# A change to a kernel

A Trainium2 kernel in raw Bass. Each change is traced through the code before it is run; then its result is given, and at the end why.

## The inputs

From the reference program:

~~~python
D_MODEL = 1024
BATCH = 1
SEQ = 256
DEPTH = 1
N_MEM = 256
EPS = 1e-6
NEG = -1e30
A_HEADS = 16
A_HEAD_DIM = 64
A_WIDTH = A_HEADS * A_HEAD_DIM
MOBA_BLOCK = 256
MOBA_TOPK = 3
MOBA_Q_CHUNK = 32
ROPE_THETA = 10000.0
B_HEADS = 8
B_KEY_DIM = 128
B_VAL_DIM = D_MODEL // B_HEADS
B_KEY_WIDTH = B_HEADS * B_KEY_DIM
B_VAL_WIDTH = B_HEADS * B_VAL_DIM
HGRN_CHUNK = 64
X_HEADS = 4
X_HEAD_DIM = D_MODEL // X_HEADS
FFN_HIDDEN = ((8 * D_MODEL + 3 * 256 - 1) // (3 * 256)) * 256
IN_WIDTHS = (A_WIDTH, A_WIDTH, A_WIDTH, B_KEY_WIDTH, B_KEY_WIDTH, B_VAL_WIDTH, B_VAL_WIDTH, D_MODEL, D_MODEL)
IN_WIDTH = A_WIDTH * 3 + B_KEY_WIDTH * 2 + B_VAL_WIDTH * 2 + D_MODEL * 2
DEPTH_2 = 2
CTX_LEN = 256
GRID_W = 64
N_MIXERS = 2
N_LAYERS_A = (DEPTH_2 + 1) // 2
N_LAYERS_B = DEPTH_2 // 2
BRANCH_WIDTH = D_MODEL
DA_HEAD_DIM = 64
DA_HEADS = BRANCH_WIDTH // (2 * DA_HEAD_DIM)
DA_QK_WIDTH = DA_HEADS * 2 * DA_HEAD_DIM
DA_IN_WIDTH = 2 * DA_QK_WIDTH + 2 * BRANCH_WIDTH
def setup_inputs(seed=0):
    out = dict(first_inputs(seed))
    for name, value in second_inputs(seed + 1).items():
        if name != "x":
            out[name + "_2"] = value
    return out
def setup_inputs(seed=0):
    import zlib
    import numpy as np
    out = dict(_drawn_inputs(seed))
    spreads = {}
    factors = {'norm_mix_g': 5.298,
     'hgrn_lb_logits': 2.695,
     'hgrn_norm_g': 7.691,
     'norm_x_g': 8.0,
     'norm_mem_g': 8.0,
     'norm_ffn_g': 3.948,
     'final_norm_g': 2.808,
     'ada_b_2': 2.678,
     'post_g_2': 2.721,
     'a_subln_g_2': 3.35,
     'b_qk_g_2': 8.0}
    for name, (base, spread) in spreads.items():
        noise = np.random.default_rng([zlib.crc32(name.encode()), seed]).standard_normal(out[name].shape)
        drawn = base * np.exp(spread * noise) if base else spread * noise
        out[name] = __import__('jax').numpy.asarray(drawn.astype(out[name].dtype))
    for name, factor in factors.items():
        out[name] = (out[name] * factor).astype(out[name].dtype)
    return out
~~~

## The kernel

This version passes the check below. Parts that the changes do not touch are left out, as marked.

~~~python
import math
from contextlib import ExitStack
import numpy as np
import concourse.bass as bass
from concourse import mybir
F32 = mybir.dt.float32
F32R = mybir.dt.float32r
I32 = mybir.dt.int32
U32 = mybir.dt.uint32
ALU = mybir.AluOpType
ACT = mybir.ActivationFunctionType
AX_X = mybir.AxisListType.X
P = 128
T = 256
D = 1024
DT = D // P
EPS = 1e-6
NEG = -1e30
FFN = 2816
FT = FFN // P
A_HEADS, A_HD = 16, 64
B_HEADS = 8
X_HEADS, X_HD = 4, 256
DA_HEADS, DA_HD = 8, 64
GQ_HEADS, GQ_KV, GQ_HD = 8, 2, 128
# ... lines 26 to 43 left out
def program(nc, dram, out_dram):
    ctx = ExitStack()
    with ctx:
# ... lines 47 to 60 left out
        def slab(name, i, shape, dt=F32, extra=0):
            return place(name, [P] + shape, dt, slab0 + i * SLAB + extra)
# ... lines 63 to 69 left out
        rt = ms
# ... lines 71 to 76 left out
        tab2 = place("tab2", [P, 4, T], F32, hmask_at)
        cs1 = place("cs1", [P, 2, T])
        cols = place("cols", [P, NCOLS])
        ada = place("ada", [P, 48, 2])
# ... lines 81 to 88 left out
        Q, K = slab("Q", 3, [DT, T]), slab("K", 4, [DT, T])
        V = slab("V", 5, [2, D])
        qb, fb, og = slab("qb", 6, [DT, T]), slab("fb", 7, [DT, T]), slab("og", 9, [DT, T])
# ... lines 92 to 99 left out
        KX, VX = slab("KX", 13, [DT, T]), slab("VX", 0, [2, D])
        HH, HLo = slab("HH", 7, [DT, T], F32R), slab("HLo", 8, [DT, T], F32R)
        GH, GL = slab("GH", 1, [DT, T], F32R), slab("GL", 2, [DT, T], F32R)
        hres = slab("hres", 3, [DT, T])
        NH, NL = slab("NH", 5, [DT, T], F32R), slab("NL", 6, [DT, T], F32R)
        QX = slab("QX", 7, [DT, T])
# ... lines 106 to 123 stand in the diff
        sc_bank = [psum("score0"), psum("score1")]
        pt_bank, o_bank, sum_bank = psum("pt_bank"), psum("o_bank"), psum("sum_bank")
        hg_banks = [(sc_bank[0], sc_bank[1]), (pt_bank, o_bank)]
        def sem(name):
            return ctx.enter_context(nc.semaphore(name))
# ... lines 129 to 151 left out
        transposed, pt_ready, pv_done, heads_out = (sem(n) for n in ("transposed", "pt_ready", "pv_done", "heads_out"))
        gates_ready = sem("gates_ready")
        hg_qk, hg_scored, hg_taken, hg_att, hg_pv, hg_out = (sem(n) for n in
# ... lines 155 to 163 left out
        steps = []
        tiles = []
        n_lin = [0]
        n_split = [0]
        n_ada = [0]
# ... lines 169 to 174 stand in the diff
                k = 0
                while k < kts and part != 1:
                    n = min(DT, kts - k)
                    tile = {"stage": stage, "t": tt, "k": k, "n": n, "kind": kind, "i": len(tiles)}
                    if kind == "split":
                        tile["s"] = n_split[0]
                        n_split[0] += 1
                    else:
                        tile["a"] = n_ada[0]
                        n_ada[0] += 1
                    tiles.append(tile)
                    pieces.append(tile)
                    k += n
            g = n_lin[0]
            n_lin[0] += 1
            stage_last[stage] = g
            slot = len(rot_uses)
            if evac[0] == "silu":
                rot_uses.append(("lin", g + 1))
                n_gate[0] += 1
            elif evac[0] == "zgate":
                n_z[0] += 1
                rot_uses.append(("z", n_z[0]))
            if part == 0:
                n_half[0] += 1
            pos = n_split[0]
            s = {"g": g, "pieces": pieces, "feat": feat, "op": op, "w": width, "evac": evac, "part": part,
                 "t": t, "stage": stage, "pos": pos, "kind": kind, "kts": kts, "half": n_half[0],
                 "slot": slot, "z": n_z[0], "gate": n_gate[0], "first_slot": None if feat or kind != "split" else (pos - 2) % HL}
            assert feat or (pos % 2 == 0)
# ... lines 205 to 211 stand in the diff
            n = n_norm[0]
            n_norm[0] += 1
            return {"n": n, "inv": 1.0 / n_in, "w": W}
        def new_sq(N, k, src, tts, K):
# ... lines 216 to 219 left out
        def sq_step(N, k, src, K=DT, after=None):
            s = new_sq(N, k, src, N["w"] // P, K)
            s["after"] = after
            s["pos"] = n_split[0]
            steps.append(("sq", s))
        def rt_step(N):
            steps.append(("rt", {"N": N, "n": N["n"], "tts": N["w"] // P}))
        def bc_step(N):
            N["r"] = n_bc[0]
            n_bc[0] += 1
            steps.append(("bc", {"N": N, "n": N["n"], "r": N["r"], "tts": N["w"] // P, "w": N["w"]}))
        def bc_with(N):
            lin_s = steps[-1][1]
            bc_step(N)
            lin_s["bc"] = steps.pop()[1]
        def gain_step(k, src, gain, H, L, after=None):
# ... lines 236 to 239 left out
        def shift_step(N, layer, st, src, H, L):
            first = n_op[0]
            n_op[0] += DT
            n_hi[0] += DT
            steps.append(("shift", {"N": N, "layer": layer, "st": st, "src": src, "H": H, "L": L, "op0": first,
                                    "hi0": n_hi[0] - DT, "u0": n_u[0], "pos": n_split[0]}))
            n_u[0] += DT
        def post_step(N, layer, st, y, res, k):
            n_res[0] += 1
            steps.append(("post", {"N": N, "layer": layer, "st": st, "y": y, "res": res, "k": k, "res_n": n_res[0]}))
            return n_res[0]
        lin_sq = [None]
        n_norm, n_sq, n_bc, n_op, n_hi, n_u, n_res, n_gate, n_half = ([0] for _ in range(9))
        units = []
        combos = []
        groups = []
        n_rope = [0]
        def rope_step(dst, halves, cos, sin, after_g=None, after_res=None):
            steps.append(("rope", {"r": n_rope[0], "dst": dst, "half": halves, "cos": cos, "sin": sin,
                                   "after_g": after_g, "after_res": after_res, "slot": len(rot_uses)}))
            n_rope[0] += 1
            rot_uses.append(("rope", n_rope[0]))
        def ada_some(k):
            for _ in range(k):
                if n_ada[0] < 48:
                    lin_step("ada", n_ada[0], DT, True, None, 2, "ada", "ada")
        def attention(new_units, fill):
            todo = []
            for cb in new_units:
                cb["c"] = len(combos)
                combos.append(cb)
                for u in cb["units"]:
                    u["u"] = len(units)
                    u["c"] = cb["c"]
                    units.append(u)
                cb["pvo"], cb["g0"] = len(pvs), len(groups)
                if cb["pv"]:
                    cb["o"] = len(pvs)
                    pvs.append(cb)
                    if cb["last"]:
                        cb["grp"] = len(groups)
                        groups.append(cb)
                todo.append(cb)
            for u in todo[0]["units"]:
                steps.append(("score_mm", u))
                steps.append(("score_exp", u))
            prev = None
            for j, cb in enumerate(todo):
                steps.append(("pscale", cb))
                nxt = todo[j + 1]["units"] if j + 1 < len(todo) else []
                for u in nxt:
                    steps.append(("score_mm", u))
                if prev is not None and prev["pv"]:
                    steps.append(("values", prev))
                fill()
                steps.append(("transp", cb))
                for u in nxt:
                    steps.append(("score_exp", u))
                if prev is not None and prev["pv"]:
                    steps.append(("values_out", prev))
                prev = cb
            steps.append(("values", prev))
            steps.append(("values_out", prev))
        pvs = []
        NX = new_norm(D, T)
        ops = []
# ... lines 306 to 311 left out
        def feat8(stage, op, evac, width=T, kts=DT, fill=None):
            for t in range(8):
                lin_step(stage, t, kts, True, op, width, evac)
                if fill:
                    fill(t)
# ... lines 317 to 339 left out
        def head_a(h):
# ... lines 341 to 346 left out
            vh = [V[:, i, h * 64:h * 64 + 64] for i in range(2)]
# ... lines 348 to 362 left out
        attention([head_a(h) for h in range(A_HEADS)], fill_w)
# ... lines 364 to 375 left out
        ops = []
        for k in range(DT):
            gain_step(k, memT[:, k, :], "norm_mem", MH[:, k, :], ML[:, k, :])
            ops.append(n_op[0])
        MW = operand(MH, ML, ops=ops)
        kv = [("k_x", t, ("R", KX, NM), True) for t in range(8)] + [("v_x", t, ("tok", VX, t, NM), False) for t in range(0, 8, 2)]
# ... lines 382 to 409 stand in the diff
            n_op[0] += 1
# ... lines 411 to 417 stand in the diff
                lin_step(stage, t, kts, True, op, T, ("add", hres))
                sq_step(N, t, hres[:, t, :], DT, ("g", n_lin[0] - 1))
# ... lines 420 to 435 stand in the diff
            for dv in range(2):
                for kt in range(2):
                    pv.append((dv * 256, 256, VX[:, kt, h * 256 + dv * 128:h * 256 + dv * 128 + 128],
                               (kt * 256, 256), kt == 0, kt == 1))
            return {"units": [u], "blocks": [(0, 0), (128, 256), (256, 128), (384, 384)], "out": (0, 128), "pv": pv,
# ... lines 441 to 470 stand in the diff
            lin_step("q_2", t, DT, True, W2, 2 * T, ("act", Q2))
            if t:
                rope_step(Q2[:, t - 1, 0:T], 32, tab2[:, 0, :], tab2[:, 1, :], n_lin[0] - 2)
        for t in range(8):
            lin_step("k_2", t, DT, True, W2, 2 * T, ("act", K2))
            rope_step(K2[:, t - 1, 0:T] if t else Q2[:, 7, 0:T], 32, tab2[:, 0, :], tab2[:, 1, :], n_lin[0] - 2)
# ... lines 477 to 482 left out
        def head_da(h):
            made = []
            vh = [V2[:, i, h * 128:h * 128 + 128] for i in range(4)]
            for part in range(3):
                us = []
                for s in range(2):
                    qq = Q2[64 * s:64 * s + 64, h, :]
                    kk_ = K2[64 * s:64 * s + 64, h, :]
                    if part < 2:
                        segs = [(0, 512, None)]
                        mm = [(0, 512, qq[:, part * 128:part * 128 + 128], kk_, True, True)]
                    else:
                        segs = [(0, 256, None), (256, 256, None)]
                        mm = [(i * 256, 256, qq[:, 256 + i * 128:384 + i * 128], kk_[:, 256:512], True, True)
                              for i in range(2)]
                    us.append({"segs": segs, "scale": DA_HD ** -0.5, "rt": None, "mm": mm, "need_g": stage_last["v_2"],
# ... lines 499 to 581 stand in the diff
            made = []
            for part in range(2):
                u = {"segs": [(0, 512, None)], "scale": GQ_HD ** -0.5, "need_g": stage_last["v_3"], "need_rope": roped_3,
                     "rt": rt[:, q_norms[h]["n"], part:part + 1],
# ... lines 586 to 595 stand in the diff
        heads_3 = len(groups)
        feat8("z_3", W3x, ("zgate", QB, BH, BL))
        NZ = new_norm(D, T)
        for t in range(8):
            lin_step("w_out1", t, DT, True, operand(BH, BL), T, ("act", YB))
            sq_step(NZ, t, YB[:, t, :], DT, ("g", n_lin[0] - 1))
        rt_step(NZ)
        bc_step(NZ)
        for k in range(DT):
            last_res = post_step(NZ, 1, 0, YB[:, k, :], X2, k)
        splits = [t for t in tiles if t["kind"] == "split"]
        assert n_norm[0] <= 40
        done_groups = seen_rt = seen_bc = seen_c = 0
        for kind, s in steps:
            if kind in ("sq", "sqmm", "bc") or "bc" in s:
                (s["bc"] if "bc" in s else s).update(n_rt=seen_rt, n_bc=seen_bc)
            if kind == "rt":
                s["i"] = s["N"]["rti"] = seen_rt
                seen_rt += 1
            seen_bc += kind == "bc" or "bc" in s
            seen_c += kind == "transp"
            s["combos"] = seen_c
# ... lines 618 to 624 stand in the diff
                uses = len(range(b, g + 1, NLIN))
                if uses:
                    eng.wait_ge(lin_out[b], uses)
        def lin_done(eng, s):
            if s["kind"] == "ada":
                eng.wait_ge(ada_used, s["pieces"][0]["a"] + 1)
            elif s["part"] == 0:
                eng.wait_ge(half_done, s["half"])
            else:
                eng.wait_ge(w_used, s["pos"])
        def source_ready(eng, after, first):
            if after is None:
                eng.wait_ge(x_in, 16)
            elif after == "mem":
# ... lines 639 to 646 stand in the diff
                eng.wait_ge(res_ready, after[1])
            elif after[0] == "heads":
                eng.wait_ge(heads_out, after[1])
        def half_views(i):
            grp, r = divmod(i, ROUNDS)
# ... lines 652 to 658 left out
        def landed(eng, tile):
            eng.wait_ge(w_landed[tile["i"] % RAW], 16 * (tile["i"] // RAW + 1))
        def rot_free(eng, slot):
            if slot >= 2:
                kind, n = rot_uses[slot - 2]
                if kind == "rope":
                    eng.wait_ge(roped, n)
                elif kind == "z":
                    eng.wait_ge(gate_used, n)
                else:
                    eng.wait_ge(lin_out[n % NLIN], n // NLIN + 1)
        block = ctx.enter_context(nc.Block())
        @block.sync
        def _(sp):
            sp.dma_start(cols[:, :], dram["cols"]).then_inc(cols_in, 16)
            sp.dma_start(xT[:, :, :], dram["xT"]).then_inc(x_in, 16)
            for name, dst in (("positions", rot[:, 0, 0:T].bitcast(I32)), ("ident", ident[:, :]),
                              ("ones", ones[:, :]), ("causal", causal[:, :]), ("hmask", hmask[:, :, :])):
                sp.dma_start(dst, dram[name]).then_inc(const_in, 16)
# ... lines 678 to 687 left out
                sp.dma_start(raw[:, i % RAW, 0:n], dram[tile["stage"]][tile["t"], :, tile["k"] * P:tile["k"] * P + n])\
# ... lines 689 to 692 left out
            sp.dma_start(out_dram, X2[:, :, :]).then_inc(stored, 16)
            sp.wait_ge(stored, 16)
        @block.tensor
        def _(pe):
# ... lines 697 to 706 left out
            def products(s):
# ... lines 708 to 720 left out
                if s["stage"] in ("br_attn", "wo_x"):
                    pe.wait_ge(heads_out, s["groups"])
# ... lines 723 to 729 left out
                H, L, wide = op["H"], op["L"], op["wide"]
# ... lines 731 to 740 left out
                for tile in s["pieces"]:
# ... lines 742 to 746 left out
                    for k in range(tile["n"]):
# ... lines 748 to 751 left out
                        if new:
                            pe.wait_ge(op_ready, op["ops"][kk])
# ... lines 754 to 774 left out
            def sq(s):
# ... lines 776 to 796 left out
            def score(u):
                i = u["u"]
                if i >= 2:
                    pe.wait_ge(exped, i - 1)
                if i == A_HEADS:
# ... lines 802 to 808 stand in the diff
            def transp(cb):
                c = cb["c"]
                pe.wait_ge(probs_ready, c + 1)
                if c:
                    pe.wait_ge(pt_ready, c)
                src = probs[:, cb["units"][-1]["u"] % 4, :]
# ... lines 815 to 817 left out
            def values(cb):
                pe.wait_ge(pt_ready, cb["c"] + 1)
                if cb["first"] and cb["g0"]:
                    pe.wait_ge(heads_out, cb["g0"])
# ... lines 822 to 826 left out
            def hform(s):
                i, r = s["i"], s["r"]
                pe.wait_ge(hg_qk, i + 1)
# ... lines 830 to 833 left out
                else:
                    pe.wait_ge(heads_out, att_a_groups)
                if s["grp"] == 1 and r == 1:
                    pe.wait_ge(hg_out, 2)
                banks = hg_banks[i % 2]
                for h in range(4):
                    hh = 4 * s["grp"] + h
                    qv = qk[i % 2][:, 0, h, :]
                    kv_ = kh[:, hh, :] if r < 2 else qk[i % 2][:, 1, h, :]
# ... lines 843 to 851 left out
            def hvalues(s):
                grp = s["grp"]
                after_lin(pe, stage_last["g_b"])
                pe.wait_ge(hg_taken, (grp + 1) * (LEVELS + 2))
# ... lines 856 to 872 left out
        def _(pool):
            nc.gpsimd.memset(mhalf[:, :], -0.5).then_inc(pool_const, 1)
            pool.wait_ge(pool_const, 1)
            for kind, s in steps:
# ... lines 877 to 885 left out
                if kind == "load_again":
                    pool.wait_ge(hg_out, 4)
                    pool.dma_start(hres[:, :, :], dram["xT"]).then_inc(x_again, 16)
                    pool.dma_start(tab2[:, :, :], dram["tab2"]).then_inc(tab_in, 16)
                if kind == "load_ctx":
                    pool.wait_ge(w_used, w_out_pos)
                    pool.dma_start(XC[:, :, :], dram["ctxT"]).then_inc(ctx_in, 16)
                if kind == "hform" and s["r"] >= 2:
                    i, r = s["i"], s["r"]
                    pool.wait_ge(hg_dec, s["grp"] * LEVELS + r - 1)
                    pool.wait_ge(hg_scored, i - 1)
                    half, _f, Bv, _q, kv_, _qd, kd = half_views(i)
                    w = 2 * half if i < 4 else half
                    nc.gpsimd.tensor_tensor(kd[:, :, 0:w], kv_[:, :, 0:w], Bv[:, :, 0:w], ALU.mult).then_inc(hg_k, 1)
        @block.scalar
        def _(act):
# ... lines 902 to 908 left out
            def split(upto, stream):
# ... lines 910 to 929 left out
            def square(s, src, W):
# ... lines 931 to 933 left out
                dst = sqr[:, m % 2, 0:W]
                if len(src.shape) == 3:
                    dst = dst.rearrange("p (h t) -> p h t", h=src.shape[1])
                scal.activation(dst, src, ACT.Square).then_inc(sq_ready, 1)
            def sq(s):
                source_ready(act, s["after"], s["k"] == 0)
                square(s, s["src"], s["N"]["w"])
            def linear(s):
# ... lines 942 to 947 left out
                elif ev[0] == "tok":
# ... lines 949 to 953 left out
                    else:
                        n = ev[3]["n"]
                        act.wait_ge(rt_ready, ev[3]["rti"] + 1)
                        for tt in range(2):
                            ins = scal.activation(ev[1][:, tt, cs], bank[:, tt * 2 * P:(tt + 1) * 2 * P], ACT.Copy,
                                                  scale=rt[:, n, tt:tt + 1])
# ... lines 960 to 968 left out
                elif ev[0] == "qk3":
                    lin_done(act, s)
                    square(s["sq"], bank[:, 0:W], W)
                    scal.activation(ev[1][:, t, 0:W], bank[:, 0:W], ACT.Copy, scale=col(*ev[2])).then_inc(free, 1)
# ... lines 973 to 978 left out
            def gain(s):
# ... lines 980 to 983 left out
                scal.activation(s["H"], s["src"], ACT.Copy, scale=col(s["gain"], s["k"])).then_inc(op_hi, 1)
            def shift(s):
                if s["pos"]:
                    act.wait_ge(w_used, s["pos"])
                for k in range(DT):
                    act.wait_ge(u_ready, s["u0"] + k + 1)
                    scal.activation(s["H"][:, s["st"], k, :], probs[:, k % 2, 0:T], ACT.Identity,
                                    bias=ada[:, 24 * s["layer"] + k, s["st"]:s["st"] + 1]).then_inc(op_hi, 1)
            def rope(s):
# ... lines 993 to 1002 left out
            def score(u):
# ... lines 1004 to 1007 left out
                for j, (c0, w, mask) in enumerate(u["segs"]):
                    dst = probs[:, i % 4, c0:c0 + w]
                    ins = scal.activation(dst, dst if mask is not None else sc_bank[i % 2][:, c0:c0 + w], ACT.Exp,
                                          bias=stat[:, 0, i % 4, j:j + 1],
                                          scale=u["scale"] if u["rt"] is None else stat[:, 3, i % 4, 0:1],
                                          accum_out=stat[:, 1, i % 4, j:j + 1])
                ins.then_inc(exped, 1)
            def transp(cb):
# ... lines 1016 to 1018 left out
                for src, dst, cs in cb["copies"]:
                    src = pt_bank[:, src]
                    if cs is not None:
                        dst = dst[:, cb["c"] % 2, cs]
                    else:
                        src = src.rearrange("p (a n) -> p a n", a=dst.shape[1])
                    scal.copy(dst, src).then_inc(pt_ready, 1)
            def hvalues(s):
                for j in range(2):
                    act.wait_ge(hg_pv, 2 * s["grp"] + j + 1)
                    a = 4 * s["grp"] + 2 * j
                    scal.copy(qb[:, a:a + 2, :], sc_bank[j][:, :].rearrange("p (h t) -> p h t", h=2))\
                        .then_inc(hg_out, 1)
# ... lines 1032 to 1038 left out
                        pos += tile["kind"] == "split"
# ... lines 1040 to 1045 left out
        def _(dve):
# ... lines 1047 to 1053 left out
            def split(upto, stream):
# ... lines 1055 to 1066 left out
            def setup(s):
                dve.wait_ge(const_in, 80)
                vec.tensor_scalar(lamt[:, 5:6], col("subln"), 1.0 - LAM_INIT, None, ALU.mult)
                chain(vec.tensor_copy(cs1[:, 0, :], rot[:, 0, 0:T].bitcast(I32)))
                chain(vec.tensor_scalar(rot[:, 1, 0:T], cs1[:, 0, :], col("invfreq"), None, ALU.mult))
                for j, shift in ((0, 0.25), (1, 0.0)):
                    ang, turns, dst = rot[:, 1, 0:T], rot[:, 1, T:2 * T], cs1[:, j, :]
# ... lines 1074 to 1080 left out
                    chain(vec.tensor_scalar(dst, dst, PI_F, -PI_F, ALU.min, ALU.max)) if j == 0 else \
                        vec.tensor_scalar(dst, dst, PI_F, -PI_F, ALU.min, ALU.max).then_inc(tables, 1)
# ... lines 1083 to 1096 left out
                vec.tensor_scalar(lamt[:, 4:5], lamt[:, 4:5], -LAM_INIT, None, ALU.add).then_inc(tables, 1)
            def two_parts(H, L, src):
                chain(vec.tensor_copy(H, src))
                return vec.tensor_sub(L, src, H.bitcast(F32))
            def r_of(N, w):
# ... lines 1102 to 1107 stand in the diff
                bank = lin[g % NLIN]
                free = lin_out[g % NLIN]
                if ev[0] in ("act", "tok", "qk3"):
                    return
                lin_done(dve, s)
                if ev == "ada":
                    vec.tensor_scalar(ada[:, t, :], bank[:, 0:2], col("ada_b", t), None, ALU.add).then_inc(free, 1)
                elif ev[0] == "R":
                    vec.tensor_mul(ev[1][:, t, :], bank[:, 0:W], r_of(ev[2], W)).then_inc(free, 1)
                elif ev[0] == "silu":
                    rot_free(dve, s["slot"])
                    vec.tensor_mul(rot[:, s["slot"] % 2, 0:W], bank[:, 0:W], r_of(ev[2], W)).then_inc(free, 1)
                elif ev[0] == "up":
# ... lines 1121 to 1124 left out
                    two_parts(FH[:, t, :], FL[:, t, :], r).then_inc(free, 1)
                elif ev[0] == "zgate":
                    O_, H, L = ev[1:]
# ... lines 1128 to 1130 left out
                    two_parts(H[:, t, :], L[:, t, :], r).then_inc(gate_used, 1)
# ... lines 1132 to 1146 left out
            def bc(s):
                N, w = s["N"], s["tts"]
                dve.wait_ge(rt_ready, N["rti"] + 1)
# ... lines 1150 to 1163 left out
            def gain(s):
                dve.wait_ge(op_hi, s["hi"])
                vec.scalar_tensor_tensor(s["L"], s["src"], col(s["gain"], s["k"]), s["H"].bitcast(F32), ALU.mult,
                                         ALU.subtract).then_inc(op_ready, 1)
            def shift(s):
                r = r_of(s["N"], T)
                j0, st = 24 * s["layer"], s["st"]
# ... lines 1171 to 1178 left out
                for k in range(DT + 1):
# ... lines 1180 to 1182 left out
                        vec.scalar_tensor_tensor(probs[:, k % 2, 0:T], s["src"][:, k, :], coef[:, 0, k:k + 1], r,
                                                 ALU.mult, ALU.mult).then_inc(u_ready, 1)
                    if k:
                        j = k - 1
                        dve.wait_ge(op_hi, s["hi0"] + k)
                        vec.scalar_tensor_tensor(s["L"][:, st, j, :], probs[:, j % 2, 0:T], ada[:, j0 + j, st:st + 1],
                                                 s["H"][:, st, j, :].bitcast(F32), ALU.add, ALU.subtract)\
# ... lines 1190 to 1196 stand in the diff
                    if s["res_n"] > 1:
                        dve.wait_ge(res_ready, s["res_n"] - 1)
                    dve.wait_ge(transposed, s["combos"])
                    chain(vec.tensor_mul(coef[:, 1, :], ada[:, j0 + 16:j0 + 24, st], colr(f"post{s['layer']}")))
                u = probs[:, 2 + k % 2, 0:T]
                chain(vec.scalar_tensor_tensor(u, s["y"], coef[:, 1, k:k + 1], r, ALU.mult, ALU.mult))
                vec.tensor_add(s["res"][:, k, :], s["res"][:, k, :], u).then_inc(res_ready, 1)
            def final(s):
# ... lines 1205 to 1207 left out
                vec.scalar_tensor_tensor(X2[:, k, :], hres[:, k, :], col("final", k), r_of(s["N"], T), ALU.mult,
                                         ALU.mult).then_inc(res_ready, 1)
            def headn(s):
                w = s["N"]["w"]
                r = r_of(s["N"], w)
                if s["gain"] is None:
# ... lines 1214 to 1220 stand in the diff
            def hgate(s):
                pr = s["pr"]
                r = r_of(s["N"], 512)
                dve.wait_ge(hg_out, 4)
                for j in range(2):
                    h = 2 * pr + j
# ... lines 1227 to 1231 left out
                two_parts(HH[:, two, :], HLo[:, two, :], qb[:, two, :]).then_inc(op_ready, 1)
            def rope(s):
# ... lines 1234 to 1237 left out
                vec.tensor_mul(s["dst"], s["dst"], s["cos"])
                chain(vec.tensor_mul(r, r, s["sin"]))
                vec.tensor_add(s["dst"], s["dst"], r).then_inc(roped, 1)
            def score(u):
# ... lines 1242 to 1245 left out
                for j, (c0, w, mask) in enumerate(u["segs"]):
                    src = sc_bank[i % 2][:, c0:c0 + w]
# ... lines 1248 to 1256 left out
                if u["rt"] is None:
                    vec.tensor_scalar(m, m, -u["scale"], None, ALU.mult).then_inc(maxed, 1)
                else:
                    dve.wait_ge(rt_ready, seen_rt_q)
                    vec.tensor_scalar(stat[:, 3, i % 4, 0:1], u["rt"], u["scale"], None, ALU.mult)
                    vec.tensor_scalar(m, m, -u["scale"], u["rt"], ALU.mult, ALU.mult).then_inc(maxed, 1)
# ... lines 1263 to 1283 left out
            def values(cb):
# ... lines 1285 to 1288 left out
                if ev[0] == "split":
# ... lines 1290 to 1294 left out
                    ins.then_inc(heads_out, 1)
                else:
                    vec.tensor_copy(ev[1], o_bank[:, 0:ev[2]]).then_inc(heads_out, 1)
            def hprep(s):
# ... lines 1299 to 1304 left out
            def hform(s):
                i, r, grp = s["i"], s["r"], s["grp"]
# ... lines 1307 to 1309 left out
                if i == 1:
                    after_lin(dve, g_br_attn)
                sc = P ** -0.5
                if r == 0:
                    vec.tensor_scalar(qk[i % 2][:, 0, :, :], qb[:, hs, :], sc, None, ALU.mult).then_inc(hg_qk, 1)
                    if i:
                        dve.wait_ge(hg_k, key_rounds(i))
                    chain(vec.tensor_copy(decF[:, :, :], fb[:, hs, :]))
                    chain(vec.memset(decB[:, :, :], 1.0))
                    return
                half, Fv, Bv, qv, kv_, qd, _kd = half_views(i)
                lo = 0 if i < 4 or r == 1 else half
                vec.scalar_tensor_tensor(qd[:, :, lo:2 * half], qv[:, :, lo:2 * half], sc, Fv[:, :, lo:2 * half],
                                         ALU.mult, ALU.mult).then_inc(hg_qk, 1)
# ... lines 1324 to 1331 left out
                dve.wait_ge(hg_qk, i + 1)
                vec.tensor_mul(Fv[:, :, half:2 * half], Fv[:, :, half:2 * half], end1).then_inc(hg_dec, 1)
                dve.wait_ge(hg_dec, grp * LEVELS + r)
            def htake(s):
                i, r, grp = s["i"], s["r"], s["grp"]
# ... lines 1337 to 1351 left out
                                                  banks[j][:, :].rearrange("p (a n) -> p a n", n=P))
                    else:
                        ins = vec.tensor_copy(probs[:, 2, 2 * j * P:(2 * j + 2) * P].rearrange("p (a n) -> p a n", n=P),
                                              banks[j][:, :].rearrange("p (a n) -> p a n", n=2 * P)[:, :, 0:P])
# ... lines 1356 to 1362 stand in the diff
                    for tile in s["pieces"]:
                        split(pos + LOOK, tile["i"])
                        pos += tile["kind"] == "split"
                        stream = tile["i"] + 1
# ... lines 1367 to 1375 left out
def constants():
# ... lines 1377 to 1387 left out
    tok = np.arange(T)
# ... lines 1389 to 1431 left out
    arrays["ada"] = np.concatenate([tiled(a["ada_w_2"][i]) for i in range(2)])
# ... lines 1433 to 1440 left out
~~~

## The check

Each version is built for the chip and then run in the instruction-level simulator with its race detector on. The run must end, and the outputs must be finite and agree with the reference within bounds. A version can fail by a data race, a semaphore race, a deadlock, NaN or inf, wrong values, a read of memory that it has not written, or a refusal by the build. The simulator fills memory that was never written with NaN and refuses most reads of bytes that still belong to an earlier tile.

## Change 1, to the kernel above

~~~diff
--- before.py
+++ after.py
@@ -106,18 +106,18 @@
         CH, CL = slab("CH", 8, [DT, T], F32R), slab("CL", 9, [DT, T], F32R)
         FH, FL = slab("FH", 7, [FT, T], F32R), slab("FL", 10, [FT, T], F32R)
         X2, XC = slab("X2", 0, [DT, T]), slab("XC", 1, [DT, T])
-        WH, WL = slab("WH", 6, [2, DT, T], F32R), slab("WL", 8, [2, DT, T], F32R)
-        wideT = slab("wideT", 4, [2, 4, 512])
-        Q2, K2 = slab("Q2", 10, [DT, 2 * T]), slab("K2", 12, [DT, 2 * T])
-        V2 = slab("V2", 2, [4, D])
-        ZH, ZL = slab("ZH", 12, [DT, 2 * T], F32R), slab("ZL", 2, [DT, 2 * T], F32R)
-        Y2 = slab("Y2", 6, [DT, 2 * T])
+        WH, WL = slab("WH", 12, [2, DT, T], F32R), slab("WL", 3, [2, DT, T], F32R)
+        wideT = [slab("wideT0", 2, [4, 512]), slab("wideT1", 5, [4, 512])]
+        Q2, K2 = slab("Q2", 10, [DT, 2 * T]), slab("K2", 8, [DT, 2 * T])
+        V2 = slab("V2", 6, [4, D])
+        ZH, ZL = slab("ZH", 8, [DT, 2 * T], F32R), slab("ZL", 6, [DT, 2 * T], F32R)
+        Y2 = slab("Y2", 12, [DT, 2 * T])
         QB = slab("QB", 10, [DT, T])
         KB = slab("KB", 11, [GQ_KV, 2 * T])
         VB = slab("VB", 11, [4, GQ_KV * GQ_HD], F32, SLAB // 2)
-        BH, BL = slab("BH", 12, [DT, T], F32R), slab("BL", 13, [DT, T], F32R)
-        YB = slab("YB", 6, [DT, T])
-        W3H, W3L = slab("W3H", 2, [2, DT, T], F32R), slab("W3L", 8, [2, DT, T], F32R)
+        BH, BL = slab("BH", 8, [DT, T], F32R), slab("BL", 9, [DT, T], F32R)
+        YB = slab("YB", 12, [DT, T])
+        W3H, W3L = slab("W3H", 6, [2, DT, T], F32R), slab("W3L", 3, [2, DT, T], F32R)
         def psum(name):
             return ctx.enter_context(nc.psum_tensor(name, [P, 512], F32))
         lin = [psum(f"lin{i}") for i in range(NLIN)]
@@ -169,6 +169,12 @@
         n_z = [0]
         rot_uses = []
         stage_last = {}
+        lin_of = {}
+        pending = []
+        defer = [False]
+        def evac_pending():
+            while pending:
+                steps.append(("evac", pending.pop(0)))
         def lin_step(stage, t, kts, feat, op, width, evac, kind="split", part=None):
             pieces = []
             for tt in ([t] if feat else [t, t + 1]):
@@ -205,7 +211,11 @@
             if evac[0] == "qk3":
                 s["sq"] = new_sq(evac[3], 0, None, width // P, 1)
                 lin_sq[0] = s["sq"]
+            s["later"] = defer[0]
             steps.append(("lin", s))
+            lin_of[stage, t] = g
+            if defer[0]:
+                pending.append(s)
         def operand(H, L, wide=False, ops=None):
             return {"H": H, "L": L, "wide": wide, "ops": ops}
         def new_norm(n_in, W):
@@ -382,28 +392,37 @@
         ROUNDS = LEVELS + 2
         def hform(i):
             steps.append(("hform", {"grp": i // ROUNDS, "r": i % ROUNDS, "i": i}))
+        def hg_norm(pr):
+            N = new_norm(P, 512)
+            sq_step(N, 0, qb[:, 2 * pr:2 * pr + 2, :], 1, ("hg", 2 * (pr // 2) + 2))
+            hg_norms.append(N)
+            rt_step(N)
+        hg_norms = []
+        defer[0] = True
         hform(0)
         for i in range(2 * ROUNDS):
             if i + 1 < 2 * ROUNDS:
                 hform(i + 1)
+            steps.append(("htake", {"grp": i // ROUNDS, "r": i % ROUNDS, "i": i}))
+            evac_pending()
             if kv:
                 n, t, ev, feat = kv.pop(0)
                 lin_step(n, t, DT, feat, MW, T, ev)
                 if n == "k_x" and t == 0:
                     bc_with(NM)
+                ada_some(1)
             else:
                 ada_some(2)
-            steps.append(("htake", {"grp": i // ROUNDS, "r": i % ROUNDS, "i": i}))
             if i % ROUNDS == ROUNDS - 1:
                 steps.append(("hvalues", {"grp": i // ROUNDS}))
+            if i in (ROUNDS, ROUNDS + 1):
+                hg_norm(i - ROUNDS)
+        evac_pending()
+        defer[0] = False
         steps.append(("load_again", {}))
-        hg_norms = []
-        for pr in range(4):
-            N = new_norm(P, 512)
-            sq_step(N, 0, qb[:, 2 * pr:2 * pr + 2, :], 1, "hg")
-            hg_norms.append(N)
-            rt_step(N)
-            ada_some(1)
+        hg_norm(2)
+        hg_norm(3)
+        ada_some(6)
         ops = []
         for pr, N in enumerate(hg_norms):
             bc_step(N)
@@ -411,7 +430,7 @@
             steps.append(("hgate", {"N": N, "pr": pr}))
             ops += [n_op[0]] * 2
         feat8("br_hgrn", operand(HH, HLo, ops=ops), ("gate_b", None))
-        def residual(stage, op, kts, gain, H, L, W2=None):
+        def residual(stage, op, kts, gain, H, L, beside=None):
             N = new_norm(D, T)
             ops = []
             for t in range(8):
@@ -420,16 +439,22 @@
                 if gain:
                     gain_step(t, hres[:, t, :], gain, H[:, t, :], L[:, t, :], ("g", n_lin[0] - 1))
                     ops.append(n_op[0])
+                if t == 0 and beside:
+                    beside()
             rt_step(N)
+            ada_some(3 if gain else 0)
             return N, operand(H, L, ops=ops) if gain else None
         N3, op3 = residual("w_out", operand(GH, GL), DT, "norm_x", NH, NL)
         steps.append(("load_ctx", {}))
-        for t in range(8):
-            lin_step("q_x", t, DT, True, op3, T, ("R", QX, N3))
-            if t == 0:
-                bc_with(N3)
+        q_todo = list(range(8))
+        def q_x():
+            lin_step("q_x", q_todo.pop(0), DT, True, op3, T, ("R", QX, N3))
+        q_x()
+        bc_with(N3)
+        for _ in range(3):
+            q_x()
         def head_x(h):
-            u = {"segs": [(0, 256, None), (256, 256, None)], "scale": X_HD ** -0.5, "rt": None, "need_g": stage_last["q_x"],
+            u = {"segs": [(0, 256, None), (256, 256, None)], "scale": X_HD ** -0.5, "rt": None, "need_q": 2 * h + 1,
                  "mm": [(s * 256, 256, QX[:, 2 * h + k, s * 128:s * 128 + 128], KX[:, 2 * h + k, :], k == 0, k == 1)
                         for s in range(2) for k in range(2)]}
             pv = []
@@ -441,30 +466,40 @@
                     "copies": [(slice(0, 512), probsT, slice(0, 512))], "first": True, "last": True,
                     "evac": ("split", [(CH[:, 2 * h + dv, :], CL[:, 2 * h + dv, :], slice(dv * 256, dv * 256 + 256))
                                        for dv in range(2)])}
-        attention([head_x(h) for h in range(X_HEADS)], lambda: ada_some(3))
+        def fill_x():
+            if q_todo:
+                q_x()
+                q_x()
+                ada_some(1)
+            else:
+                ada_some(5)
+        attention([head_x(h) for h in range(X_HEADS)], fill_x)
         N4, op4 = residual("wo_x", operand(CH, CL), DT, "norm_ffn", NH, NL)
         for t in range(FT):
             lin_step("gate", t, DT, True, op4, T, ("silu", None, N4))
             if t == 0:
                 bc_with(N4)
             lin_step("up", t, DT, True, op4, T, ("up", None, N4))
-        N5, _ = residual("ffn_out", operand(FH, FL), FT, None, None, None)
+        ada_some(48)
+        g_ada = stage_last["ada"]
+        NP = [new_norm(D, T), new_norm(D, T)]
+        for k in range(DT):
+            sq_step(NP[1], k, XC[:, k, :], DT, "ctx")
+        rt_step(NP[1])
+        ops_c = []
+        def ctx_norm():
+            bc_step(NP[1])
+            shift_step(NP[1], 0, 1, XC, WH, WL)
+            ops_c.extend(n_op[0] - DT + k + 1 for k in range(DT))
+        N5, _ = residual("ffn_out", operand(FH, FL), FT, None, None, None, ctx_norm)
         bc_step(N5)
-        NP = [new_norm(D, T), new_norm(D, T)]
         for k in range(DT):
             n_res[0] += 1
             steps.append(("final", {"N": N5, "k": k, "res_n": n_res[0]}))
             sq_step(NP[0], k, X2[:, k, :], DT, ("res", n_res[0]))
         rt_step(NP[0])
-        ada_some(48)
-        g_ada = stage_last["ada"]
-        for k in range(DT):
-            sq_step(NP[1], k, XC[:, k, :], DT, "ctx")
-        rt_step(NP[1])
-        ops = []
-        for st, src in ((0, X2), (1, XC)):
-            bc_step(NP[st])
-            shift_step(NP[st], 0, st, src, WH, WL)
+        bc_step(NP[0])
+        shift_step(NP[0], 0, 0, X2, WH, WL)
         ops2 = [n_op[0] - DT + k + 1 for k in range(DT)]
         W2 = operand(WH, WL, True, ops2)
         for t in range(8):
@@ -499,83 +534,103 @@
                                "need_rope": roped_2})
                 if part < 2:
                     blocks = [(kt * 128, kt * 128) for kt in range(4)]
-                    copies = [(slice(0, 512), wideT[:, h % 2, :, part * 128:part * 128 + 128], None)]
+                    copies = [(slice(0, 512), wideT[h % 2][:, :, part * 128:part * 128 + 128], None)]
                 else:
                     blocks = [(0, 0), (128, 256), (256, 128), (384, 384)]
-                    copies = [(slice(0, 512), wideT[:, h % 2, 2:4, 256:512], None)]
+                    copies = [(slice(0, 512), wideT[h % 2][:, 2:4, 256:512], None)]
                 pv = []
                 if part == 2:
                     for n, kt in enumerate((2, 3, 0, 1)):
                         w = 512 if kt >= 2 else 256
-                        pv.append((0, w, vh[kt], wideT[:, h % 2, kt, 0:w], n == 0, n == 3))
+                        pv.append((0, w, vh[kt], wideT[h % 2][:, kt, 0:w], n == 0, n == 3))
                 made.append({"units": us, "blocks": blocks, "out": (0, 128), "pv": pv, "copies": copies, "head": h,
                              "first": True, "last": True, "evac": ("copy", Q2[:, h, :], 512)})
             return made
-        attention([c for h in range(DA_HEADS) for c in head_da(h)], lambda: None)
-        heads_2 = len(groups)
+        heads_before = len(groups)
         sub = []
-        for h in range(DA_HEADS):
+        fills = [0]
+        def sub_norm(h):
             N = new_norm(P, 512)
             sub.append(N)
-            sq_step(N, 0, Q2[:, h, :], 1, ("heads", heads_2 - DA_HEADS + h + 1))
+            sq_step(N, 0, Q2[:, h, :], 1, ("heads", heads_before + 3 * h + 3))
             rt_step(N)
         def sub_apply(h):
             bc_step(sub[h])
             n_res[0] += 1
-            steps.append(("headn", {"N": sub[h], "dst": Q2[:, h, :], "gain": ("subln", 0), "res_n": n_res[0]}))
+            steps.append(("headn", {"N": sub[h], "dst": Q2[:, h, :], "gain": ("subln", 0), "res_n": n_res[0],
+                                    "heads": heads_before + 3 * h + 3}))
+        def fill_da():
+            h, part = divmod(fills[0], 3)
+            fills[0] += 1
+            if part == 1 and h >= 1:
+                sub_norm(h - 1)
+            if part == 2 and h >= 1:
+                sub_apply(h - 1)
+        attention([c for h in range(DA_HEADS) for c in head_da(h)], fill_da)
+        sub_norm(DA_HEADS - 1)
         for t in range(8):
-            sub_apply(t)
             lin_step("z_2", t, DT, True, W2, 2 * T, ("zgate", Q2, ZH, ZL))
-        feat8("w_out0", operand(ZH, ZL), ("act", Y2), 2 * T)
-        NY = [new_norm(D, T), new_norm(D, T)]
-        for st in range(2):
-            for k in range(DT):
-                sq_step(NY[st], k, Y2[:, k, st * T:(st + 1) * T], DT, ("g", n_lin[0] - 1))
-            rt_step(NY[st])
+            if t == 0:
+                sub_apply(DA_HEADS - 1)
+        NY = new_norm(D, 2 * T)
+        for t in range(8):
+            lin_step("w_out0", t, DT, True, operand(ZH, ZL), 2 * T, ("act", Y2))
+            sq_step(NY, t, Y2[:, t, :], DT, ("g", n_lin[0] - 1))
+        rt_step(NY)
         NQ = [new_norm(D, T), new_norm(D, T)]
         ops3 = []
-        for st in range(2):
+        def add_y(st, ks):
             res = XC if st else X2
-            bc_step(NY[st])
-            for k in range(DT):
-                r = post_step(NY[st], 0, st, Y2[:, k, st * T:(st + 1) * T], res, k)
+            for k in ks:
+                r = post_step(NY, 0, st, Y2[:, k, st * T:(st + 1) * T], res, k)
                 sq_step(NQ[st], k, res[:, k, :], DT, ("res", r))
-            rt_step(NQ[st])
+            if ks[-1] == DT - 1:
+                rt_step(NQ[st])
+        def norm_q(st):
             bc_step(NQ[st])
-            shift_step(NQ[st], 1, st, res, W3H, W3L)
+            shift_step(NQ[st], 1, st, XC if st else X2, W3H, W3L)
             ops3.append([n_op[0] - DT + k + 1 for k in range(DT)])
+        bc_step(NY)
+        add_y(0, range(DT))
+        norm_q(0)
         W3x = operand(W3H, W3L, False, ops3[0])
-        W3 = operand(W3H, W3L, True, ops3[1])
         q_norms = [new_norm(P, T) for _ in range(GQ_HEADS)]
         k_norms = [new_norm(P, 2 * T) for _ in range(GQ_KV)]
+        late = None
+        def finish(late):
+            if late is None:
+                return
+            steps.append(("sqmm", late["sq"]))
+            rt_step(late["N"])
+            if late["t"] is not None:
+                rope_step(QB[:, late["t"], :], 64, tab2[:, 2, :], tab2[:, 3, :], late["g"])
         def q_tile(t):
             lin_step("q_3", t, DT, True, W3x, T, ("qk3", QB, ("qk_g", 0), q_norms[t]))
-            return steps[-1][1]["sq"], q_norms[t], n_lin[0] - 1
+            finish(late)
+            return {"sq": lin_sq[0], "N": q_norms[t], "g": n_lin[0] - 1, "t": t}
+        for t in range(2):
+            late = q_tile(t)
+        finish(late)
         late = None
-        def finish(late):
-            steps.append(("sqmm", late[0]))
-            rt_step(late[1])
-            if late[2] is not None:
-                rope_step(QB[:, late[0]["t"], :], 64, tab2[:, 2, :], tab2[:, 3, :], late[2])
-        for t in range(GQ_HEADS):
-            now = q_tile(t)
-            now[0]["t"] = t
-            if late:
-                finish(late)
-            late = now
+        add_y(1, range(DT))
+        norm_q(1)
+        W3 = operand(W3H, W3L, True, ops3[1])
+        for t in range(2, 6):
+            late = q_tile(t)
         for t in range(GQ_KV):
             lin_step("k_3", t, DT, True, W3, 2 * T, ("qk3", KB, ("qk_g", 1), k_norms[t]))
             finish(late)
-            late = (lin_sq[0], k_norms[t], None)
-        for part in range(2):
-            lin_step("v_3", 0, DT, False, W3, 2 * T, ("tok", VB, 0, None), "split", part)
-            if part == 0:
-                finish(late)
+            late = {"sq": lin_sq[0], "N": k_norms[t], "t": None}
+        for t in range(6, 8):
+            late = q_tile(t)
+        finish(late)
         for t in range(GQ_KV):
             bc_step(k_norms[t])
             n_res[0] += 1
             steps.append(("headn", {"N": k_norms[t], "dst": KB[:, t, :], "gain": None, "res_n": n_res[0]}))
             rope_step(KB[:, t, 0:T], 64, tab2[:, 2, :], tab2[:, 3, :], None, n_res[0])
+        for part in range(2):
+            lin_step("v_3", 0, DT, False, W3, 2 * T, ("tok", VB, 0, None), "split", part)
         roped_3 = n_rope[0]
         def head_gq(h):
             kv_ = h // (GQ_HEADS // GQ_KV)
@@ -586,10 +641,10 @@
                      "mm": [(0, 512, QB[:, h, part * 128:part * 128 + 128], KB[:, kv_, :], True, True)]}
                 pv = []
                 if part == 1:
-                    pv = [(0, 256, VB[:, kt, kv_ * 128:kv_ * 128 + 128], wideT[:, h % 2, kt, 0:256], kt == 0, kt == 3)
+                    pv = [(0, 256, VB[:, kt, kv_ * 128:kv_ * 128 + 128], wideT[h % 2][:, kt, 0:256], kt == 0, kt == 3)
                           for kt in range(4)]
                 made.append({"units": [u], "blocks": [(kt * 128, kt * 128) for kt in range(4)], "out": (0, 128),
-                             "pv": pv, "copies": [(slice(0, 512), wideT[:, h % 2, :, part * 128:part * 128 + 128], None)],
+                             "pv": pv, "copies": [(slice(0, 512), wideT[h % 2][:, :, part * 128:part * 128 + 128], None)],
                              "head": h, "first": True, "last": True, "evac": ("copy", QB[:, h, :], T)})
             return made
         attention([c for h in range(GQ_HEADS) for c in head_gq(h)], lambda: None)
@@ -618,7 +673,7 @@
             s["groups"] = done_groups
             if kind == "values_out" and s["last"]:
                 done_groups += 1
-        seen_rt_q = q_norms[-1]["rti"] + 1
+        seen_rt_q = max(n["rti"] for n in q_norms + k_norms) + 1
         w_out_pos = max(s["pos"] for k, s in steps if k == "lin" and s["stage"] == "w_out")
         def after_lin(eng, g):
             for b in range(NLIN):
@@ -639,8 +694,8 @@
                 eng.wait_ge(mem_in, 16)
             elif after == "ctx":
                 eng.wait_ge(ctx_in, 16)
-            elif after == "hg":
-                eng.wait_ge(hg_out, 4)
+            elif after[0] == "hg":
+                eng.wait_ge(hg_out, after[1])
             elif after[0] == "g":
                 after_lin(eng, after[1])
             elif after[0] == "res":
@@ -802,7 +857,7 @@
                     pe.wait_ge(hg_out, 4)
                 if "need_rope" in u:
                     pe.wait_ge(roped, u["need_rope"])
-                after_lin(pe, u["need_g"])
+                after_lin(pe, lin_of["q_x", u["need_q"]] if "need_q" in u else u["need_g"])
                 for c0, w, q_, k_, st, sp_ in u["mm"]:
                     last = nc.tensor.matmul(sc_bank[i % 2][:, c0:c0 + w], q_, k_, start=st, stop=sp_)
                 last.then_inc(scored, 1)
@@ -1102,6 +1157,9 @@
                 dve.wait_ge(rstd_ready, N["r"] + 1)
                 return rstd[:, N["r"] % 2, 0:w]
             def linear(s):
+                if not s["later"]:
+                    evacuate(s)
+            def evacuate(s):
                 if "bc" in s:
                     bc(s["bc"])
                 g, ev, t, W = s["g"], s["evac"], s["t"], s["w"]
@@ -1190,7 +1248,7 @@
                             .then_inc(op_ready, 1)
             def post(s):
                 k, st = s["k"], s["st"]
-                r = r_of(s["N"], T)
+                r = r_of(s["N"], s["N"]["w"])[:, st * T:(st + 1) * T]
                 if k == 0:
                     after_lin(dve, stage_last["w_out1" if s["layer"] else "w_out0"])
                     j0 = 24 * s["layer"]
@@ -1214,7 +1272,7 @@
                     after_lin(dve, stage_last["k_3"])
                     vec.tensor_mul(s["dst"], s["dst"], r).then_inc(res_ready, 1)
                 else:
-                    dve.wait_ge(heads_out, heads_2)
+                    dve.wait_ge(heads_out, s["heads"])
                     vec.scalar_tensor_tensor(s["dst"], s["dst"], lamt[:, 5:6], r, ALU.mult, ALU.mult)\
                         .then_inc(res_ready, 1)
                 dve.wait_ge(res_ready, s["res_n"])
@@ -1356,7 +1414,7 @@
                 ins.then_inc(hg_taken, 1)
             do = {"setup": setup, "lin": linear, "rt": rt_, "bc": bc, "cosr": cosr, "gain": gain, "shift": shift,
                   "post": post, "final": final, "headn": headn, "hgate": hgate, "score_exp": score, "pscale": prob,
-                  "values_out": values, "rope": rope, "hprep": hprep, "hform": hform, "htake": htake}
+                  "values_out": values, "rope": rope, "hprep": hprep, "hform": hform, "htake": htake, "evac": evacuate}
             pos = stream = 0
             for kind, s in steps:
                 if kind == "lin":
~~~

### Trace

1. Hunks in order.
   - Slabs: WH 12-13, WL 3-4, wideT split into 2 and 5, K2/ZH 8-9, V2/ZL 6-7, Y2 12-13, BH 8, BL 9, YB 12, W3H 6-7, W3L 3-4.
   - `lin_of`, `pending`, `defer` and the "evac" step; `s["later"]`.
   - Recurrence loop: `htake` moves ahead of the linears, evacuation is late, `hg_norm` moves inside, ada tiles are redistributed.
   - `residual` gains `beside`; q_x is spread over `fill_x`; `need_q` replaces `need_g`.
   - Context norm and shift move inside ffn_out.
   - Differential attention: `fill_da`, `sub_norm`, `sub_apply`, with waits on `heads_out` at `heads_before + 3 * h + 3`.
   - NY becomes one norm of width 512; q_3, k_3, v_3 are reordered; `seen_rt_q` covers the k norms.
   - `hg` waits take a count; `evacuate` is split from `linear`; `post` slices r; `headn` waits on `s["heads"]`.

2. Slabs. `[DT, T]` in fp32 is 8 KiB, one slab. FH takes 22 KiB: slabs 7 to 9.75. FL takes 10 to 12.75. Does the context shift during ffn_out hit live data? With st = 1 it writes WH[:, 1] in slab 13 and WL[:, 1] in slab 4. FL ends inside 12 and hres is slab 3, so neither is touched. KX in slab 13 was last read by the cross-attention scores, and the ACT side waits `act.wait_ge(w_used, s["pos"])`, a position after wo_x. The later st = 0 shift writes WH slab 12 and WL slab 3. It comes after `final` on the Vector engine and after the rt of N5, so hres and FL are finished with.

3. Later slabs. During differential attention the live set is X2 0, XC 1, wideT 2 and 5, WL 3-4, V2 6-7, K2 8-9, Q2 10-11, WH 12-13: disjoint. ZH overwrites K2 and ZL overwrites V2 only in z_2, after attention. Y2 overwrites WH after z_2. W3H in 6-7 replaces ZL after w_out0, and W3L in 3-4 replaces WL. Layout by itself closes.

4. Late evacuation. Can the Tensor engine starve for a linear bank? Eight banks less sc 2, pt, o and sum leave at most three for `lin`. Each iteration runs `evac_pending()` and then issues at most two linears, so at most two are unevacuated. For i = 0, k_x 0 and one ada are pending; PE has already issued hform(1), so DVE `htake(1)` can finish and reach the evac that contains bc(NM). In a middle trip the same pair is pending, and at the end `evac_pending()` flushes it. A v_x tile goes to ACT, and the DVE evac returns at `if ev[0] in ("act", "tok", "qk3")`. No cycle shows.

5. hg_norm. At i = ROUNDS, pr = 0 waits `hg_out` 2*(0//2)+2 = 2; group 0's hvalues step stands one iteration earlier and increments twice. pr = 1 also waits for 2. pr = 2 and 3 wait for 4, after the second hvalues. These counts agree with the two `then_inc(hg_out, 1)` per group.

6. q_x. Tiles 0 to 3 precede attention. Head 0 needs tile 1 and head 1 needs tile 3. The fill of j = 0 issues 4 and 5 before head 2's score at j = 1; the fill of j = 1 issues 6 and 7 before head 3's score at j = 2. `lin_of["q_x", 2h+1]` exists for all four. The ada calls are capped at 48.

7. Context norm in ffn_out. After t = 0 the steps are sq(N5, 0), then bc(NP[1]), then sq(N5, 1). The Vector table has no "sq" entry, so sums stay in PSUM until rt. Could the broadcast disturb an open sum? PE's sq and bc bodies are left out, so bank columns and start flags cannot be read; this remains a possible fault.

8. The new `heads_out` targets. Let G = `heads_before = len(groups)`. What raises `heads_out`? In `attention`, `pvs.append(cb)` and `groups.append(cb)` stand under `if cb["pv"]:`. The later steps are guarded by `if prev is not None and prev["pv"]:` before `values_out`. In `head_da`, `pv = []` is filled only under `if part == 2:`. Parts 0 and 1 therefore have an empty list, join no group and emit no mid-loop values_out. One head adds one to `heads_out`, through `vec.tensor_copy(ev[1], o_bank[:, 0:ev[2]]).then_inc(heads_out, 1)`.
   The removed code agrees: with `heads_2 = len(groups)` after eight heads, it waited `heads_2 - DA_HEADS + h + 1` = G + h + 1.
   The new target is G + 3h + 3: G+3 for h = 0, G+12 for h = 3, G+24 for h = 7. Attention ends at G + 8.

9. Are those targets reached some other way before they are needed? Run the loop.
   - j = 0, 1, 2 are head 0; the fills do nothing because h = 0.
   - j = 3 (head 1, part 0): prev is combo 2 with pv, so values and values_out make `heads_out` = G + 1.
   - j = 4 (head 1, part 1): prev is combo 3, no pv. `fill_da` sees part 1, h = 1 and calls `sub_norm(0)`, so `sq_step(..., ("heads", G + 3))`.
   - ACT runs `source_ready`, which is `eng.wait_ge(heads_out, after[1])` with G + 3. The value is G + 1.
   G + 2 needs head 1's values, after its part 2 at j = 5; G + 3 needs head 2, after j = 8.

10. Can those heads proceed past the stopped ACT? In step order ACT still owes the `transp` copy of combo 4, which raises `pt_ready`, and the `score_exp` of combo 5, which raises `exped`. Both stand after the blocked square in its stream. The Trainium skill says the ScalarE queue is strict FIFO, so neither overtakes. PE's transpose of combo 5 needs `pe.wait_ge(pt_ready, c)`, and the values for head 1 need `pt_ready` at their own combo + 1. PE cannot produce head 1's output, DVE cannot copy it, and `heads_out` stays at G + 1. The cycle closes: ACT waits for heads 1 and 2, and they wait for ACT. It depends on no timing.

11. Rest of the diff. `headn` waits on the same overlarge target. For h = 7 it asks for G + 24 before grouped attention starts, while differential attention gives only G + 8; eight more heads would reach G + 16, still short. NY at width 512 uses slice st*T to (st+1)*T, which matches Y2. Its rstd slot r%2 survives one later bc (NQ[0]) until add_y(1); NQ[1]'s bc reuses it afterwards. W3 at st = 1 is written before k_3 reads it. `seen_rt_q` is raised and the k norms' rt steps precede attention, so that wait can be met.

12. Weighing. The interleaved sum of step 7 is earlier in the program, but its deciding lines are left out. The wait for G + 3 while the count is G + 1 is certain on every schedule and keeps the run from ending. The forecast is a deadlock in differential attention, at head 1's second part, because the threshold counts three groups per head where one is made.

Verdict before the run: it deadlocks (chance of passing: 3 in 100).

### Result

The version deadlocked.

~~~text
DeadlockException: Deadlock detected!
simulate(): machine quiescent with 10 timeline(s) still parked — deadlock:
  Core 0: PE waits for DVE, DVE waits for PE.
  Core 0: PE is stuck at I-3544 (Matmult, kernel.py:850): rstd_ready (Sem131) is 1 and must be >= 2. DVE I-14385 (TensorCopy, kernel.py:1215) would add 1, but DVE is stuck at it; 23 more instructions would add to it.
  Core 0: DVE is stuck at I-14385 (TensorCopy, kernel.py:1215): bc_ready (Sem130) is 1 and must be >= 2. PE I-3544 (Matmult, kernel.py:850) would add 1, but PE is stuck at it; 23 more instructions would add to it.
  Core 0: PL is stuck at I-10851 (EventSemaphore, just before kernel.py:954): hg_dec (Sem139) is 2 and must be >= 3. DVE I-14401 (TensorTensor, kernel.py:1391) would add 1, but comes 9 instructions after I-14385, where DVE is stuck; 11 more instructions would add to it.
  Core 0: ACT is stuck at I-11621 (EventSemaphore, just before kernel.py:973): w_landed4 (Sem104) is 192 and must be >= 208. SP I-390 (DMACopy, kernel.py:743) would add 16, but SP is stuck at it; 31 more instructions would add to it.
  Core 0: SP is stuck at I-390 (DMACopy, kernel.py:743): ada_used (Sem110) is 0 and must be >= 1. PE I-3555 (Matmult, kernel.py:772) would add 1, but comes 9 instructions after I-3544, where PE is stuck; 47 more instructions would add to it.
~~~

## Trying a fix

DVE's TensorCopy holds until `bc_ready` is 2; PE's broadcast Matmult, which would supply that, holds until `rstd_ready` is 2, which only that TensorCopy supplies. `evac_pending` appends the linear's own dictionary again. `bc_with(NM)` records `n_bc` 1 at "lin" and raises `seen_bc` to 2; at "evac", `"bc" in s` holds again, so `n_bc` becomes 2 and `seen_bc` 3. PE likely waits on that field. The counting pass must skip "evac"; the step order may stay. Step 10's deadlock lay behind this one: its two `3 * h + 3` targets must be `h + 1`. Also, in `residual`, `ctx_norm` broadcasts between N5's first and second sums. The `n_rt` and `n_bc` fields make a shared PSUM bank likely, so `beside()` moves ahead of `sq_step`.

~~~diff
--- before.py
+++ after.py
@@ -436,10 +436,10 @@
             for t in range(8):
                 lin_step(stage, t, kts, True, op, T, ("add", hres))
+                if t == 0 and beside:
+                    beside()
                 sq_step(N, t, hres[:, t, :], DT, ("g", n_lin[0] - 1))
                 if gain:
                     gain_step(t, hres[:, t, :], gain, H[:, t, :], L[:, t, :], ("g", n_lin[0] - 1))
                     ops.append(n_op[0])
-                if t == 0 and beside:
-                    beside()
             rt_step(N)
             ada_some(3 if gain else 0)
@@ -553,5 +553,5 @@
             N = new_norm(P, 512)
             sub.append(N)
-            sq_step(N, 0, Q2[:, h, :], 1, ("heads", heads_before + 3 * h + 3))
+            sq_step(N, 0, Q2[:, h, :], 1, ("heads", heads_before + h + 1))
             rt_step(N)
         def sub_apply(h):
@@ -559,5 +559,5 @@
             n_res[0] += 1
             steps.append(("headn", {"N": sub[h], "dst": Q2[:, h, :], "gain": ("subln", 0), "res_n": n_res[0],
-                                    "heads": heads_before + 3 * h + 3}))
+                                    "heads": heads_before + h + 1}))
         def fill_da():
             h, part = divmod(fills[0], 3)
@@ -663,4 +663,6 @@
         done_groups = seen_rt = seen_bc = seen_c = 0
         for kind, s in steps:
+            if kind == "evac":
+                continue
             if kind in ("sq", "sqmm", "bc") or "bc" in s:
                 (s["bc"] if "bc" in s else s).update(n_rt=seen_rt, n_bc=seen_bc)
~~~

Skipping "evac" leaves `n_bc` at 1 for NM and keeps every later count equal to its broadcast's ordinal, so PE can start. Each differential head then waits for its own single group. The context broadcast precedes N5's first sum and stays within ffn_out. The main risk is a further fault behind these: bank use by broadcasts during attention, reused slabs, or a left-out wait that assumed the old step order. That leaves passing somewhat more likely than not. Chance of passing: 62 in 100.

The patched version failed with a data race.

~~~text
RaceCondition: Single-core race (core 0)
WRITE(decF_91) without proper synchronization with prior op READ(decF_91) which is DVE instruction #441, but this WRITE is only synchronized with DVE instructions through #438.
Prior Instruction I-14501 : DVE TensorScalarPtr wait:S[hg_scored]>=7 out=[dt.float32@qk0_93_set+128:[[2048, 128], [256, 4], [1, 128]]] in=[dt.float32@qb_79_set+128:[[2048, 128], [256, 4], [1, 128]], 0.08838834764831845, dt.float32@decF_91_set+128:[[1024, 128], [256, 4], [1, 128]]] op0=AluOpType.mult reverse0=False op1=AluOpType.mult reverse1=False apply_transpose=False is_tensor_scalar_addr=False is_scalar_tensor_tensor=True is_tensor_tensor_scan=False negate_second_output=False  update:S[hg_qk]++1
[cut]
~~~

### A second try, on top of the first

The first deadlock is gone; a race it hid now shows. I-14501 waits `hg_scored` >= 7, so likely is `hform(8)`'s product: it reads `decF` and raises `hg_qk`. The racing write is cut off, but is likely `tensor_copy(decF, fb)` of `hform(9)`, whose `r == 0` branch never waits on `hg_qk`. Before the change, linear 7 was evacuated in between; PE issued it after waiting for that `hg_qk`. Deferral leaves only the preceding iteration's linears there. The branch needs `wait_ge(hg_qk, i)` before its own increment. The same tie vanished in `htake`: group 1's first take is no longer behind PE's `hvalues(0)`, which likely reads what takes write, so it waits for `hg_out` 2; successive `hg_taken` increments are ordered by a wait too.

~~~diff
--- before.py
+++ after.py
@@ -1372,4 +1372,6 @@
                 sc = P ** -0.5
                 if r == 0:
+                    if i:
+                        dve.wait_ge(hg_qk, i)
                     vec.tensor_scalar(qk[i % 2][:, 0, :, :], qb[:, hs, :], sc, None, ALU.mult).then_inc(hg_qk, 1)
                     if i:
@@ -1395,4 +1397,8 @@
             def htake(s):
                 i, r, grp = s["i"], s["r"], s["grp"]
+                if i:
+                    dve.wait_ge(hg_taken, i)
+                if i == ROUNDS:
+                    dve.wait_ge(hg_out, 2)
                 if r == 0:
                     if grp == 1:
~~~

The `hg_qk` wait counts the prior product before the branch adds its own increment, so the `decF` read is ordered ahead of the overwrite. The `hg_taken` wait counts only earlier takes. `hg_out` reaches 2 from group 0's values, which need its own takes and linears already issued, so no cycle appears. Another ordering that the early evacuation once supplied, or a fault in later phases the run has not reached, may still show. Chance of passing: 57 in 100.

The patched version passed the check.

With the counting pass, `h + 1` targets and moved `beside()` in place, the run bears out the `hg_qk` wait; the patched version was not run on a chip. It cures that race but adds more order than the message asks. The two `htake` waits, guesses at left-out lines, and `beside()` are unproven. "The same tie vanished in `htake`" is false: the linear of that iteration was a v_x tile already before the change, and for "tok" the Vector engine's `linear` returns without a wait, so no evacuation had tied that take to `hvalues(0)`.

## Why change 1 failed

A wait target counts increments, so a step record that carries a broadcast may be counted only once. Before the change `lin_step` appended it once, as "lin". The target could never be met, so a chip would hang too; the Trainium skill's page "Debugging Trainium Hangs" names unsatisfiable semaphore waits as a usual cause.

The race has another rule: the check wants a Vector engine write ordered after the last read by a wait, direct or by way of another engine, or by an explicit drain, even when both stand on that one engine. The message is cut before it names the write; by the step order, the evacuation of linear 7 had supplied that order by accident.

The trace in hindsight. The outcome was reached by a wrong cause: the run stopped much earlier, in the recurrence loop. Step 4 decided wrongly: "No cycle shows" is false. It followed banks but never ran the counting pass, and did not ask which orderings the early evacuation had supplied, so it missed the `decF` race as well. Step 12's "a deadlock in differential attention" misplaces the stop. The target `heads_before + 3 * h + 3` in steps 8 to 11 is a separate fault by the code (G + 3 asked, G + 1 present); the patched version has `heads_before + h + 1`, but no run met the old target. Step 7's doubt rests on left-out lines; the patched version moves `beside()`, so no run settles it.

To carry over. When a change puts one shared step record into a step list twice, replay every counting pass over that list and compare each wait target it writes with the number of increments issued before it. When it also delays a step, list what the old order waited for and find a wait that still supplies it.
